# A change to a kernel

A Trainium2 kernel in raw Bass. Each change is traced through the code before it is run; then its result is given, and at the end why.

## The inputs

From the reference program:

~~~python
D_MODEL = 1024
BATCH = 1
SEQ = 1024
DEPTH = 1
DEC_BATCH = 8
DEC_SEQ = 1
PAST_LEN = 8192
PAGE_SIZE = 128
MIX_WIDTH = D_MODEL
HEAD_DIM = 64
RWKV_WIDTH = MIX_WIDTH // 2
RWKV_HEADS = RWKV_WIDTH // HEAD_DIM
RWKV_DECAY_LORA = 64
RWKV_A_LORA = 64
RWKV_GATE_LORA = 128
RWKV_GN_EPS = 64e-5
SWA_WIDTH = MIX_WIDTH - RWKV_WIDTH
SWA_HEADS = SWA_WIDTH // HEAD_DIM
SWA_KV_HEADS = 2
SWA_GROUP = SWA_HEADS // SWA_KV_HEADS
WINDOW = 128
ROPE_THETA = 10000.0
ATTN_SCALE = HEAD_DIM ** -0.5
D_FF = 2816
CONV_WIDTH = 3
NORM_EPS = 1e-6
MASK_VALUE = -1e30
RWKV_SIZES = (RWKV_WIDTH, RWKV_WIDTH, RWKV_WIDTH, RWKV_DECAY_LORA, RWKV_A_LORA, RWKV_GATE_LORA)
RWKV_COLS = sum(RWKV_SIZES)
SWA_SIZES = (SWA_WIDTH, SWA_KV_HEADS * HEAD_DIM, SWA_KV_HEADS * HEAD_DIM)
PROJ_COLS = RWKV_COLS + sum(SWA_SIZES)
kernel_name = 'hymba_rwkv7_swa_sink_convffn_step'
~~~

The reference program's inputs, by name, type and shape:

~~~text
x_prompt: float32 [1, 1024, 1024]
x_sample: float32 [8, 1, 1024]
state_rwkv_wkv: float32 [1, 8, 8, 64, 64]
state_rwkv_shift: float32 [1, 8, 1792]
cache_swa_k: float32 [1, 8, 128, 2, 64]
cache_swa_v: float32 [1, 8, 128, 2, 64]
state_ffn_conv: float32 [1, 8, 2, 5632]
c_prompt: float32 [1, 1024]
c_sample: float32 [8, 1024]
w_ada: float32 [1, 1024, 6144]
b_ada: float32 [1, 6144]
norm_pre_mix: float32 [1, 1024]
norm_post_mix: float32 [1, 1024]
norm_pre_ffn: float32 [1, 1024]
norm_post_ffn: float32 [1, 1024]
w_in: float32 [1, 1024, 2560]
rwkv_mu: float32 [1, 1792]
rwkv_w0: float32 [1, 512]
rwkv_w_up: float32 [1, 64, 512]
rwkv_a0: float32 [1, 512]
rwkv_a_up: float32 [1, 64, 512]
rwkv_g_up: float32 [1, 128, 512]
rwkv_k_k: float32 [1, 512]
rwkv_k_a: float32 [1, 512]
rwkv_r_k: float32 [1, 8, 64]
rwkv_ln_w: float32 [1, 512]
rwkv_ln_b: float32 [1, 512]
swa_sinks: float32 [1, 8]
w_out: float32 [1, 1024, 1024]
ffn_w_up: float32 [1, 1024, 5632]
ffn_conv_w: float32 [1, 3, 5632]
ffn_conv_b: float32 [1, 5632]
ffn_w_down: float32 [1, 2816, 1024]
~~~

## The kernel

This version passes the check below. Parts that the changes do not touch are left out, as marked.

~~~python
from contextlib import ExitStack
import numpy as np
import concourse.bass as bass
from concourse import mybir
F32 = mybir.dt.float32
F32R = mybir.dt.float32r
U32 = mybir.dt.uint32
BF16 = mybir.dt.bfloat16
ALU = mybir.AluOpType
ACT = mybir.ActivationFunctionType
AX = mybir.AxisListType
P = 128
D = 1024
KD = D // P
T = 1024
NS = 8
N = T + NS
# ... lines 18 to 24 left out
FC = FF // P
CW = 3
C = 64
NCH = T // C
NT = T // P
PW = N + 2
PO = 2
# ... lines 32 to 37 left out
BLK = 16
# ... lines 39 to 47 left out
def columns(table):
    at, n = {}, 0
    for name, width in table:
        at[name] = (n, n + width)
# ... lines 52 to 54 left out
PARAM_AT, PARAM_N = columns(PARAMS)
def build_program(nc, io):
    ctx = ExitStack()
    with ctx:
# ... lines 59 to 82 left out
        (PT,), REM = place([("PT", [P, PC, PW], F32)], PT0)
# ... lines 84 to 88 left out
        (S4, PR, VA, Kf, Vf, KTs, kvrow, sS, sP, sPT, mx, nm, sk, den, rd), at = place([
            ("S4", [P, 4, 4, 2 * P], F32), ("PR", [P, 2, 4, 2, P], F32),
            ("VA", [P, NT, P], F32), ("Kf", [P, NS, P], F32), ("Vf", [P, NS, P], F32), ("KTs", [P, NS, P], F32),
            ("kvrow", [NS, 2, P], F32), ("sS", [P, 64], F32), ("sP", [64, P], F32), ("sPT", [P, 64], F32),
            ("mx", [P, 4, 4], F32), ("nm", [P, 4, 4], F32), ("sk", [P, 4, 4], F32), ("den", [P, 4, 4], F32),
            ("rd", [P, 4, 4], F32)], REM)
# ... lines 95 to 97 left out
        (VJ, EB, VI, BN, KN, vTm, LT, MkT, DA, dtmp), at = place([
            ("VJ", [P, 2, NCH, C], F32), ("EB", [P, N + 64], F32), ("VI", [P, 2, NCH, C], F32), ("BN", [P, 2, NCH, C], F32),
            ("KN", [P, 2, NCH, C], F32), ("vTm", [P, NCH, C], F32), ("LT", [P, NCH, C], F32), ("MkT", [P, NCH, C], F32),
            ("DA", [P, BLK, BLK], F32), ("dtmp", [P, 64], F32)], REM)
        assert at <= RING - 3 * 4 * T
        (UNI, KB, Dm, DT, MP), at = place([
            ("UNI", [P, 7, NCH, C], F32), ("KB", [P, NCH, C], F32), ("Dm", [P, NCH, C], F32), ("DT", [P, NCH, C], F32),
            ("MP", [P, NCH, C], F32)], RING - 3 * 4 * T)
        Aff, R, Alpha = (UNI[:, 0], UNI[:, 4]), (UNI[:, 1], UNI[:, 3]), UNI[:, 2]
        AFF_R, READS = (UNI[:, 0:2], UNI[:, 3:5]), (UNI[:, 1:3], UNI[:, 2:4])
        ST, ET = UNI[:, 5], UNI[:, 6]
        VJ, VI, BN, KN, vTm, LT, MkT, KB, Dm, DT, MP = (x[:] for x in (VJ, VI, BN, KN, vTm, LT, MkT, KB, Dm, DT, MP))
        bT, NbT = (BN[:, 0], BN[:, 1]), (BN[:, 1], BN[:, 0])
        kTm, NkT = (KN[:, 0], KN[:, 1]), (KN[:, 1], KN[:, 0])
        Bx, Beta = EB[:, 0:N], EB[:, 0:T].rearrange("p (u c) -> p u c", c=C)
# ... lines 113 to 115 left out
        (TE, DW, SMP), at = place([("TE", [P, BLK, 32], F32), ("DW", [P, BLK, BLK], F32),
            ("SMP", [P, NJ, 6, NS], F32)], FB)
        keep = nc.alloc_sbuf_tensor_at("keep", [P, T], BF16, offset=base + at)
        (V6, V32, Osm, sa), at = place([
            ("V6", [P, 6, HD], F32), ("V32", [P, 32], F32), ("Osm", [P, 32], F32), ("sa", [P, 32], F32)], at)
# ... lines 121 to 124 left out
        F4, F3 = PT[:, 18, PO:PW], PT[:, 19, PO:PW]
# ... lines 126 to 145 left out
        ps = ctx.enter_context(nc.psum_tensor("ps", [P, 8, 512], F32))
# ... lines 147 to 165 left out
        ones, ident, bones = const("ones"), const("ident"), const("headsum")
        dve_step, act_step = sem("dve_step"), sem("act_step")
# ... lines 168 to 171 left out
        sq_ready, sumsq_ready, std_ready = sem("sq_ready"), sem("sumsq_ready"), sem("std_ready")
        sq_used = sem("sq_used")
        h_ready, h_hi, h_lo = sem("h_ready"), sem("h_hi"), sem("h_lo")
        w_hi, w_lo = sem("w_hi"), sem("w_lo")
        proj_ready, proj_out = sem("proj_ready"), sem("proj_out")
# ... lines 177 to 209 stand in the diff
            if j == 0:
                pieces = [x for x in pieces if x[0] not in of_chain]
            if j == NJ - 1:
                out, n = [], 0
                for x in pieces:
# ... lines 215 to 221 stand in the diff
                        out.append(x)
                assert n == SAMPLE_STEPS - 1
                pieces = out
            return pieces
        def half_count(j, half):
            return 2 * j + half + 1
        SIGNALS = {
            "unit_mm": {"values": ["p_values"], "p1a": ["p1a_mm"], "p1b": ["p1b_mm"], "p0": ["p0_mm"], "p2a": ["p2a_mm"],
                        "p2b": ["p2b_mm"], "W1": ["W1_mm"], "X": ["X_mm"], "J1": ["J1_mm"], "J2": ["J2_mm"], "J3": ["J3_mm"],
                        "Q": ["Q_mm"], "EO": ["EO_mm"], "AR": ["AR_mm"]},
            "unit_act": {"values": ["v_tokens"], "low": ["diag_out"], "p1b": ["bt_out"], "p0": ["at_out"], "p2b": ["kt_out"],
                         "W1": ["w1_out"], "spread": ["d_ready", "dt_ready"], "X": ["x_out"], "Q": ["q_out"],
                         "EO": ["e_out", "o_part"]},
            "unit_dve": {"low": ["md_out", "low_out"], "nbt": ["nbt_out"], "mnk": ["mkt_out", "nkt_out"],
# ... lines 236 to 242 stand in the diff
        COUNTS, HOME = {}, {}
        for group, told in SIGNALS.items():
            total = 0
            for j in range(-1, NJ + 1):
                for piece, x in order(j):
# ... lines 248 to 251 left out
        def signal(name):
            return s(HOME[name])
        def nth(name, count):
            return s(HOME[name]), COUNTS[name][count - 1]
# ... lines 256 to 267 left out
        def _(sp):
            def dma(dst, src, signal):
                return nc.sync.dma_start(dst, src).then_inc(signal, 16)
# ... lines 271 to 389 left out
        def _(pe):
# ... lines 391 to 468 left out
            def values(i):
# ... lines 470 to 498 left out
            def sample_attention(n):
# ... lines 500 to 513 left out
                elif n == 2:
                    pe.wait_ge(s("s_copied"), 1)
                    nc.tensor.transpose(ps[0:64, 0, 0:P], sS[:], ident).then_inc(s("s_turns"), 1)
                elif n == 3:
                    pe.wait_ge(s("s_probs"), 1)
                    nc.tensor.transpose(ps[:, 2, 0:64], sP[:], ident[0:64, 0:64]).then_inc(s("s_turns"), 1)
# ... lines 520 to 525 left out
                                                  start=True, stop=True)
                    mm.then_inc(s("s_valued"), 1)
                    pe.wait_ge(s("s_mixed"), 1)
            def by_head_sum(bank, src):
                for t in range(3):
# ... lines 531 to 549 stand in the diff
                    if j == 0:
                        pe.wait_ge(s("tanh_w"), 1)
                        pe.wait_ge(s("mixed"), NT)
                    else:
                        pe.wait_ge(*nth("v_tokens", j))
                    for t in range(3):
                        mm = nc.tensor.matmul(ps[:, 4 + t, 0:SL], lora[0:64, j * P:(j + 1) * P],
                                              PT[0:64, 12, PO + t * SL:PO + (t + 1) * SL], start=True, stop=True)
                    mm.then_inc(signal("p_decay"), 1)
                elif piece == "rate":
                    pe.wait_ge(*nth("sig_decay", j + 1))
                    for t in range(3):
                        mm = nc.tensor.matmul(ps[:, 4 + t, 0:SL], lora[64:P, j * P:(j + 1) * P],
                                              PT[64:P, 12, PO + t * SL:PO + (t + 1) * SL], start=True, stop=True)
                    mm.then_inc(signal("p_rate"), 1)
                elif piece == "norm":
                    pe.wait_ge(*nth("sig_rate", j + 1))
                    pe.wait_ge(*nth("k_square", j + 1))
                    by_head_sum(4, F3).then_inc(signal("p_norm"), 1)
                elif piece == "bonus":
                    pe.wait_ge(*nth("k_floor", j + 1))
                    pe.wait_ge(*nth("rkk", j + 1))
# ... lines 572 to 581 stand in the diff
                elif piece == "turn_sample":
                    pe.wait_ge(*nth("v_tokens", NJ))
                    pe.wait_ge(s("smp_ready"), NJ)
                    pe.wait_ge(*nth("exps", NJ))
                    for x in range(NJ):
                        mm = nc.tensor.transpose(ps[0:48, 6, x * P:(x + 1) * P], SMP[:, x].rearrange("p q b -> p (q b)"),
                                                 ident)
                    mm.then_inc(s("smp_turns"), 1)
                elif piece == "p1a":
                    if first:
                        pe.wait_ge(*nth("alpha", j + 1))
                        pe.wait_ge(*nth("beta", j + 1))
                        pe.wait_ge(*nth("ends_ready", j + 1))
                        if j >= 1:
# ... lines 596 to 658 stand in the diff
                    if j >= 1:
                        pe.wait_ge(s("o_done"), 2 * j)
                elif c == 1:
# ... lines 662 to 668 stand in the diff
                mm.then_inc(s("state_mm"), 1)
            def outer(j, half):
                if half == 0:
                    pe.wait_ge(s("state_ready"), NCH * (j + 1))
                else:
                    pe.wait_ge(s("o_done"), 2 * j + 1)
                for c in range(max(1, 8 * half), 8 * half + 8):
                    for h in HEADS:
                        mm = nc.tensor.matmul(ps[h, 7, c % 8 * C:c % 8 * C + C], ST[h, c - 1], R[j % 2][h, c],
                                              start=True, stop=True)
                mm.then_inc(s("outer_mm"), 1)
            for j in range(-1, NJ + 1):
                for piece, x in order(j):
                    if piece == "sample":
                        sample_attention(x)
                    elif piece == "chain":
                        chain(j - 1, x)
# ... lines 686 to 701 left out
            def gn_mean(j, bank):
                by_head_sum(bank, PT[:, 8 + j, PO:PW]).then_inc(s("gn_mean"), 1)
            def gn_var(j, bank):
                pe.wait_ge(s("gn_square"), j + 1)
                by_head_sum(bank, XG[j]).then_inc(s("gn_var"), 1)
# ... lines 707 to 834 left out
        def _(act):
# ... lines 836 to 840 left out
            def inverse_root(dst, src, bias, scale):
                link(nc.scalar.activation(dst, src, ACT.Ln, bias=bias, scale=scale))
                return nc.scalar.activation(dst, dst, ACT.Exp, scale=-0.5)
# ... lines 844 to 886 left out
            for n in range(2):
                act.wait_ge(s("v_turns"), n + 1)
                nc.scalar.activation(VA[:, 4 * n:4 * n + 4, :], ps[:, 6 + n, :].rearrange("p (i c) -> p i c", c=P),
                                     ACT.Copy).then_inc(s("v_turned"), 1)
            act.wait_ge(s("kvrow_turned"), 1)
            nc.scalar.activation(kvrow[:], ps[0:NS, 6, 0:2 * P].rearrange("p (i c) -> p i c", c=P),
                                 ACT.Copy).then_inc(s("kvrow_ready"), 1)
            def exps(u):
# ... lines 895 to 900 left out
                nc.scalar.activation(sk[:, u % 4, :], sk[:, u % 4, :], ACT.Exp).then_inc(s("exped"), 1)
            def move(u):
# ... lines 903 to 907 left out
                nc.scalar.activation(PR[:, u % 2, :, kt, :],
                                     ps[:, 4:6, :].rearrange("p b (j k c) -> p (b j) k c", k=2, c=P)[:, :, kt, :],
                                     ACT.Copy).then_inc(s("probs_turned"), 1)
            def mixed_out(i):
                act.wait_ge(s("valued"), i + 1)
                nc.scalar.activation(PT[:, 14:18, PO + i * P:PO + (i + 1) * P],
                                     ps[:, 6, :].rearrange("p (j c) -> p j c", c=P),
                                     ACT.Copy).then_inc(s("mixed"), 1)
# ... lines 916 to 926 left out
            def sample_attention(n):
                if n == 0:
                    act.wait_ge(s("sk_turns"), 1)
                    nc.scalar.activation(KTs[:], ps[:, 0:2, :].rearrange("p b (i c) -> p (b i) c", c=P),
                                         ACT.Copy).then_inc(s("sk_turned"), 1)
                elif n == 1:
                    act.wait_ge(s("s_scored"), 1)
                    nc.scalar.activation(sS[:].rearrange("p (b v g) -> p v b g", v=2, g=4),
                                         ps[:, 2:4, 0:32].rearrange("p v (b g) -> p v b g", g=4), ACT.Copy).then_inc(s("s_copied"), 1)
                elif n == 2:
                    act.wait_ge(s("s_maxed"), 1)
                    nc.scalar.activation(sP[:], sP[:], ACT.Exp, bias=nm[0:64, 0, 0:1], accum_out=den[0:64, 0, 0:1])
                    nc.scalar.activation(sk[0:64, 0, 0:1], sk[0:64, 0, 0:1], ACT.Exp).then_inc(s("s_exped"), 1)
                elif n == 3:
                    act.wait_ge(s("s_turns"), 2)
                    nc.scalar.activation(sPT[:], ps[:, 2, 0:64], ACT.Copy).then_inc(s("s_turned"), 1)
                elif n == 4:
                    act.wait_ge(s("s_valued"), 1)
                    nc.scalar.activation(PT[:, 14:18, PO + T:PW], ps[:, 1, 0:32].rearrange("p (b j) -> p j b", j=4),
                                         ACT.Copy).then_inc(s("s_mixed"), 1)
            def piece_of(piece, j, x):
                half = x // 2 if piece in QUARTERS else x
                par, n = j % 2, half_count(j, half)
                u = slice(8 * half, 8 * half + 8)
                side = const("side")
                if piece == "decay":
                    act.wait_ge(*nth("p_decay", j + 1))
                    if j >= 1:
                        act.wait_ge(*nth("exps", j))
                    nc.scalar.activation(slices(F0[:]), ps[:, 4:7, 0:SL], ACT.Sigmoid, bias=param("rwkv_w0", j)
                                         ).then_inc(signal("sig_decay"), 1)
                elif piece == "rate":
                    act.wait_ge(*nth("p_rate", j + 1))
                    if j >= 1:
                        act.wait_ge(*nth("beta", j))
                        act.wait_ge(*nth("alpha", j))
# ... lines 963 to 966 left out
                    nc.scalar.activation(slices(F1[:]), ps[:, 4:7, 0:SL], ACT.Sigmoid, bias=param("rwkv_a0", j)
                                         ).then_inc(signal("sig_rate"), 1)
                    nc.scalar.activation(F3, PT[:, 4 + j, PO:PW], ACT.Square, scale=param("rwkv_k_k", j)
                                         ).then_inc(signal("k_square"), 1)
                    act.wait_ge(*nth("sig_rate", j + 1))
                    nc.scalar.activation(F4, F1[:], ACT.Identity, bias=sc_mod[:, j:j + 1], scale=param("rwkv_k_a", j)
                                         ).then_inc(signal("k_rate"), 1)
                elif piece == "norm":
# ... lines 975 to 981 stand in the diff
                    if j >= 2:
                        act.wait_ge(s("outer_mm"), 2 * j - 2)
                    nc.scalar.activation(R[par].rearrange("p u c -> p (u c)"), F0[:, 0:T], ACT.Exp, scale=-KAPPA)
                    nc.scalar.activation(Bx[:, 0:T], F0[:, 0:T], ACT.Exp, scale=KAPPA)
                    nc.scalar.activation(SMP[:, j, 1, :], F0[:, T:N], ACT.Exp, scale=-KAPPA).then_inc(signal("exps"), 1)
                elif piece == "values":
# ... lines 988 to 995 stand in the diff
                elif piece == "low":
                    act.wait_ge(*nth("p1a_mm", n))
# ... lines 998 to 1015 stand in the diff
                        act.wait_ge(*nth(turned, j + 1))
                        nc.scalar.activation(dst[:, :, 0:32], src, ACT.Identity, scale=side[:, 0:1])
                        nc.scalar.activation(dst[:, :, 32:C], src, ACT.Identity, scale=side[:, 1:2]
# ... lines 1019 to 1025 stand in the diff
                                         ).then_inc(signal("q_out"), 1)
                elif piece == "EO":
                    act.wait_ge(*nth("EO_mm", n))
                    if j >= 1:
# ... lines 1030 to 1037 stand in the diff
                        sample_attention(x)
                    elif piece not in ("chain", "outer", "solve") and tells(piece, x):
                        piece_of(piece, j + 1 if piece in PREP else j, x)
            act.wait_ge(s("or_turns"), 1)
            nc.scalar.activation(PT[:, 8:12, PO + T:PW], ps[:, 5, 0:4 * NS].rearrange("p (j b) -> p j b", b=NS),
                                 ACT.Copy).then_inc(s("o_sample"), 1)
            def gn_square(j):
                act.wait_ge(s("centred"), j + 1)
                nc.scalar.activation(XG[j], PT[:, j, PO:PW], ACT.Square).then_inc(s("gn_square"), 1)
            def gn_log(j):
                act.wait_ge(s("gn_var"), j + 1)
                nc.scalar.activation(slices(XG[j]), ps[:, 0:3, 0:SL], ACT.Ln, bias=eps[:, 1:2], scale=1.0 / HD
                                     ).then_inc(s("gn_log"), 1)
            def gn_std(j):
                act.wait_ge(s("gn_log"), j + 1)
                nc.scalar.activation(XG[j], XG[j], ACT.Exp, scale=-0.5).then_inc(s("gn_std"), 1)
            def mix_hi(k, row, signal):
                nc.scalar.activation(XS[:, k, 0], PT[:, row, PO:PW], ACT.Copy).then_inc(s(signal), 1)
# ... lines 1056 to 1082 left out
            for n in range(KD):
# ... lines 1084 to 1089 left out
                nc.scalar.activation(slices(MO[:, n]), three(n % 2), ACT.Copy).then_inc(s("out_out"), 1)
            act.wait_ge(s("sq_total"), 1)
            inverse_root(slices(rsC[:]), three(0), eps[:, 0:1], 1.0 / D).then_inc(s("std2"), 1)
# ... lines 1093 to 1097 left out
            def w3(m_slot, in_count, used):
# ... lines 1099 to 1101 left out
                nc.scalar.activation(spl3[:, m_slot, 0], raw3[:, m_slot], ACT.Copy).then_inc(s("w3_hi"), 1)
# ... lines 1103 to 1105 left out
            inverse_root(slices(rsC[:]), three(1), eps[:, 0:1], 1.0 / D).then_inc(s("std2"), 1)
            for k in range(KD):
                act.wait_ge(s("h2_ready"), k + 1)
                nc.scalar.activation(XS[:, k, 0], MO[:, k], ACT.Copy).then_inc(s("h2_hi"), 1)
            def evac_up(c, chunk, job, bank_set, before):
# ... lines 1111 to 1115 left out
                nc.scalar.activation(slices(Z[:, c]), three(bank_set), ACT.Identity, bias=col(b, chunk),
                                     scale=col(a, chunk)).then_inc(s("up_out"), 1)
            def gate_up(pair, slot):
# ... lines 1119 to 1121 left out
                nc.scalar.activation(act2[:, slot, 0], G[:], ACT.Copy).then_inc(s("g_hi"), 1)
# ... lines 1123 to 1154 left out
            for t in range(3):
# ... lines 1156 to 1160 left out
                nc.scalar.activation(Z[:, 1, THIRDS[t]], ps[:, 3 + t, 0:SL], ACT.Identity,
                                     bias=col(PARAM_AT["ffn_conv_b"][0], 2 * FC - 1),
                                     scale=col(PARAM_AT["ffn_conv_w"][0] + 2 * 2 * FC, 2 * FC - 1)).then_inc(s("third_out"), 1)
# ... lines 1164 to 1181 left out
        def _(pool):
# ... lines 1183 to 1189 left out
            def small_copies(j):
                pool.wait_ge(*nth("kf", j + 1))
                pool.wait_ge(*nth("kk", j + 1))
                for n, src in ((0, F3), (2, F4), (3, F1), (4, PT[:, j, PO:PW]), (5, PT[:, 8 + j, PO:PW])):
                    ins = nc.gpsimd.tensor_copy(SMP[:, j, n, :], src[:, T:N])
# ... lines 1195 to 1201 left out
            def solve(j, part):
# ... lines 1203 to 1232 left out
            def scale(dst, src, by):
# ... lines 1234 to 1256 left out
        def _(dve):
# ... lines 1258 to 1286 left out
            for k in range(KD):
                ins = nc.vector.tensor_tensor(xT[:, k], xT[:, k], rs[:], ALU.mult)
# ... lines 1289 to 1297 left out
            def low(k):
# ... lines 1299 to 1383 left out
            nc.vector.tensor_scalar(sc_mod[:], params("rwkv_k_a"), -1.0, 1.0, ALU.mult, ALU.add).then_inc(s("sc_ready"), 1)
# ... lines 1385 to 1405 left out
            def piece_of(piece, j, x):
                half = x // 2 if piece in QUARTERS else x
                par, n = j % 2, half_count(j, half)
                r, k, v = (PT[:, c + j, PO:PW] for c in (0, 4, 8))
                u = slice(8 * half, 8 * half + 8)
                side, half_of = const("side"), const("half")
                if piece == "scan":
                    dve.wait_ge(*nth("sig_decay", j + 1))
                    if j == 0:
                        dve.wait_ge(s("sets"), 2)
                    nc.vector.tensor_tensor_scan(F0[:, 0:T], keep[:], F0[:, 0:T], 0.0, ALU.mult, ALU.add
                                                 ).then_inc(signal("scan"), 1)
                elif piece == "kf":
                    dve.wait_ge(*nth("k_rate", j + 1))
                    nc.vector.tensor_tensor(F4, F4, k, ALU.mult).then_inc(signal("kf"), 1)
                elif piece == "rkk":
                    dve.wait_ge(*nth("kf", j + 1))
                    if j == 0:
                        dve.wait_ge(s("mixed"), NT)
                    else:
                        dve.wait_ge(*nth("p1b_mm", 2 * j))
                    nc.vector.scalar_tensor_tensor(Bx, r, param("rwkv_r_k", j), F4, ALU.mult, ALU.mult
                                                   ).then_inc(signal("rkk"), 1)
                elif piece == "kk":
                    dve.wait_ge(*nth("k_norm", j + 1))
                    dve.wait_ge(*nth("k_rate", j + 1))
                    link(nc.vector.scalar_tensor_tensor(F3, k, param("rwkv_k_k", j), F3, ALU.mult, ALU.mult))
                    nc.vector.tensor_tensor(F1[:], F1[:], F3, ALU.mult).then_inc(signal("kk"), 1)
                elif piece == "bonus":
                    dve.wait_ge(*nth("p_bonus", j + 1))
                    nc.vector.tensor_tensor(slices(k), ps[:, 4:7, 0:SL], slices(v), ALU.mult).then_inc(signal("bonus"), 1)
                elif piece == "alpha":
                    dve.wait_ge(*nth("exps", j + 1))
                    if j >= 1:
                        dve.wait_ge(*nth("p2a_mm", 2 * j))
                    nc.vector.scalar_tensor_tensor(Alpha[:, :, 1:C], unit(F3)[:, :, 1:C], -1.0, R[par][:, :, 0:C - 1],
                                                   ALU.mult, ALU.mult)
                    nc.vector.tensor_scalar(Alpha[:, :, 0:1], unit(F3)[:, :, 0:1], -1.0, None, ALU.mult
                                            ).then_inc(signal("alpha"), 1)
# ... lines 1445 to 1451 stand in the diff
                    nc.vector.tensor_tensor(Beta, unit(F1), Beta, ALU.mult).then_inc(signal("beta"), 1)
                elif piece == "ends":
                    dve.wait_ge(*nth("alpha", j + 1))
                    dve.wait_ge(s("aff"), j + 1)
                    nc.vector.tensor_tensor(R[par], unit(r), R[par], ALU.mult).then_inc(signal("ends_ready"), 1)
                elif piece == "low":
# ... lines 1458 to 1460 left out
                    reads = two_wide(half)[:, :, 1 - par]
                    nc.vector.scalar_tensor_tensor(MdA[:, u], reads[:, :, 32:C], side[:, 1:2], MdA[:, u], ALU.mult, ALU.add
                                                   ).then_inc(signal("md_out"), 1)
                    nc.vector.tensor_tensor(LT[:, u], reads, all8(const("beyond")), ALU.mult).then_inc(signal("low_out"), 1)
                elif piece == "nbt":
                    nc.vector.tensor_tensor(NbT[par][:, u], two_wide(half)[:, :, par], all8(const("upto")), ALU.mult
                                            ).then_inc(signal("nbt_out"), 1)
                elif piece == "mnk":
                    dve.wait_ge(*nth("p2a_mm", n))
                    nc.vector.tensor_tensor(MkT[:, u], two_wide(half)[:, :, 1 - par], all8(const("after")), ALU.mult
                                            ).then_inc(signal("mkt_out"), 1)
                    nc.vector.tensor_tensor(NkT[par][:, u], two_wide(half)[:, :, par], all8(const("upto")), ALU.mult
                                            ).then_inc(signal("nkt_out"), 1)
# ... lines 1474 to 1487 left out
                elif piece == "spread":
                    done = D_STEPS - 4
                    for md, src, told in ((MdA, DW[:].rearrange("p r x -> p x r"), "d_turned"), (MdB, DW[:], "dt_turned")):
# ... lines 1491 to 1494 left out
                            nc.vector.tensor_scalar(TE[:, :, z * BLK:(z + 1) * BLK], src, half_of[:, z:z + 1], None, ALU.mult
                                                    ).then_inc(s("d_step"), 1)
                        done += 2
                        d_wait(j, done)
                        nc.vector.transpose(md.rearrange("p c (z y) -> p y z c", z=2), TE[:].rearrange("p q r -> p (q r)")
# ... lines 1500 to 1511 stand in the diff
                    dve.wait_ge(s("states_out"), 16 * j)
                nc.vector.tensor_copy(ST[:, c], ps[:, 7, 0:C]).then_inc(s("state_ready"), 1)
            def outer(j, half):
                first = C if half == 0 else 0
                dve.wait_ge(s("outer_mm"), half_count(j, half))
                dve.wait_ge(*nth("o_part", half_count(j, half)))
                o = PT[:, 8 + j, PO + 512 * half + first:PO + 512 * half + 512]
                nc.vector.tensor_tensor(o, ps[:, 7, first:512], o, ALU.add).then_inc(s("o_done"), 1)
# ... lines 1520 to 1523 left out
            def sample(n):
# ... lines 1525 to 1541 left out
                elif n == 8:
                    nc.vector.tensor_reduce(Osm[:], sTmp, AX.X, ALU.add).then_inc(s("sample_o"), 1)
# ... lines 1544 to 1557 left out
            def centre(j):
                dve.wait_ge(s("gn_mean"), j + 1)
                nc.vector.scalar_tensor_tensor(slices(PT[:, j, PO:PW]), three(min(j, 1)), -1.0 / HD,
                                               slices(PT[:, 8 + j, PO:PW]), ALU.mult, ALU.add).then_inc(s("centred"), 1)
# ... lines 1562 to 1772 left out
def _consts():
# ... lines 1774 to 1789 left out
    low = np.arange(BLK)[:, None] > np.arange(BLK)[None, :]
# ... lines 1791 to 1793 left out
    half = HD // 2
# ... lines 1795 to 1874 left out
~~~

## The check

Each version is built for the chip and then run in the instruction-level simulator with its race detector on. The run must end, and the outputs must be finite and agree with the reference within bounds. A version can fail by a data race, a semaphore race, a deadlock, NaN or inf, wrong values, a read of memory that it has not written, or a refusal by the build. The simulator fills memory that was never written with NaN and refuses most reads of bytes that still belong to an earlier tile.

## Change 1, to the kernel above

~~~diff
--- before.py
+++ after.py
@@ -177,33 +177,37 @@
         S = {}
         def two_wide(half):
             return ps[:, 2 * half:2 * half + 2, :].rearrange("p b (c x s) -> p (b c) x s", x=2, s=C)
-        def one_wide(bank):
-            return ps[:, bank, :].rearrange("p (c s) -> p c s", s=C)
+        def narrow(half, side):
+            return ps[:, 2 * half:2 * half + 2, 256 * side:256 * side + 256].rearrange("p z (u s) -> p z u s", s=C)
+        def by_parity(x):
+            return x.rearrange("p (z u) c -> p z u c", z=2)
+        def place_of(c):
+            return 8 * (c // 8) + 4 * (c % 2) + c % 8 // 2
+        def bank_of(c):
+            return 2 * (c // 8) + c % 2
         HEADS = (slice(0, HD), slice(HD, P))
         SAMPLE_STEPS = 9
-        PREP = ("decay", "rate", "norm", "kf", "rkk", "kk", "bonus", "scan", "exps", "alpha", "kappa", "beta",
+        PREP = ("decay", "rate", "norm", "root", "kf", "rkk", "kk", "bonus", "scan", "exps", "alpha", "kappa", "beta",
                 "ends")
         QUARTERS = ("p1a", "p2a", "Q", "EO", "AR")
-        ONCE = ("values", "p2b", "W1")
+        ONCE = ("values",)
         def tells(piece, x):
             return x % 2 == 1 if piece in QUARTERS + ONCE else True
         def order(j):
             if j < 0:
-                return [("decay", 0), ("sample", 0), ("rate", 0), ("sample", 1), ("norm", 0), ("sample", 2), ("kf", 0),
+                return [("decay", 0), ("sample", 0), ("rate", 0), ("sample", 1), ("norm", 0), ("root", 0), ("sample", 2), ("kf", 0),
                         ("rkk", 0), ("sample", 3), ("kk", 0), ("bonus", 0), ("sample", 4), ("scan", 0), ("exps", 0),
                         ("alpha", 0), ("kappa", 0), ("beta", 0), ("ends", 0)]
-            def quarters(name):
-                return [(name, x) for x in range(4)]
-            pieces = [("p1a", 0), ("chain", 0), ("p1a", 1), ("chain", 1), ("p1a", 2), ("low", 0), ("chain", 2), ("p1a", 3),
-                      ("chain", 3), ("nbt", 0), ("values", 0), ("chain", 4), ("low", 1), ("values", 1), ("turn", 0),
-                      ("chain", 5), ("p1b", 0), ("turn", 1), ("solve", 0), ("chain", 6), ("p0", 0), ("nbt", 1), ("chain", 7),
-                      ("p1b", 1), ("chain", 8), ("p0", 1), ("decay", 0), ("chain", 9), ("p2a", 0), ("chain", 10),
-                      ("p2a", 1), ("rate", 0), ("chain", 11), ("p2a", 2), ("mnk", 0), ("chain", 12), ("p2a", 3), ("chain", 13),
-                      ("kf", 0), ("norm", 0), ("chain", 14), ("p2b", 0), ("mnk", 1), ("chain", 15), ("p2b", 1), ("outer", 0),
-                      ("W1", 0), ("W1", 1), ("spread", 0), ("outer", 1), ("rkk", 0), ("scan", 0), ("X", 0), ("X", 1),
-                      ("J1", 0), ("J1", 1), ("kk", 0), ("bonus", 0), ("J2", 0), ("J2", 1), ("J3", 0), ("J3", 1), ("exps", 0),
-                      ("Q", 0), ("Q", 1), ("alpha", 0), ("Q", 2), ("Q", 3), ("kappa", 0), ("beta", 0)]
-            pieces += quarters("EO") + [("ends", 0)] + quarters("AR")
+            pieces = [("p1a", 0), ("p1a", 1), ("chain", 0), ("p1a", 2), ("low", 0), ("chain", 1), ("p1a", 3), ("chain", 2),
+                      ("nbt", 0), ("values", 0), ("chain", 3), ("low", 1), ("values", 1), ("turn", 0), ("chain", 4),
+                      ("p1b", 0), ("p0", 0), ("chain", 5), ("turn", 1), ("solve", 0), ("nbt", 1), ("chain", 6), ("p1b", 1),
+                      ("p0", 1), ("chain", 7), ("decay", 0), ("p2a", 0), ("p2a", 1), ("chain", 8), ("mnk", 0), ("p2a", 2),
+                      ("p2a", 3), ("chain", 9), ("mnk", 1), ("p2b", 0), ("chain", 10), ("p2b", 1), ("scan", 0), ("chain", 11),
+                      ("W1", 0), ("W1", 1), ("chain", 12), ("spread", 0), ("rate", 0), ("chain", 13), ("kf", 0), ("chain", 14),
+                      ("X", 0), ("X", 1), ("chain", 15), ("norm", 0), ("J1", 0), ("J1", 1), ("outer", 0), ("rkk", 0),
+                      ("J2", 0), ("J2", 1), ("outer", 1), ("bonus", 0), ("J3", 0), ("J3", 1), ("root", 0), ("Q", 0), ("Q", 1),
+                      ("kk", 0), ("exps", 0), ("Q", 2), ("Q", 3), ("alpha", 0), ("kappa", 0), ("EO", 0), ("EO", 1), ("EO", 2),
+                      ("beta", 0), ("EO", 3), ("ends", 0), ("AR", 0), ("AR", 1), ("AR", 2), ("AR", 3)]
             of_chain = ("chain", "outer")
             if j == NJ:
                 return [x for x in pieces if x[0] in of_chain]
@@ -215,7 +219,7 @@
                     if x == ("chain", 7):
                         out.append(("turn_sample", 0))
                     if x[0] in PREP:
-                        if x[0] not in ("decay", "rate", "scan", "bonus", "norm"):
+                        if x[0] not in ("decay", "rate", "scan", "bonus", "norm", "root"):
                             out.append(("update", n))
                             n += 1
                     else:
@@ -236,7 +240,7 @@
                          "spread": ["d_turned", "dt_turned"], "J1": ["j1_out"], "J2": ["j2_out"], "J3": ["j3_out"],
                          "AR": ["ar_out"]},
             "prep_mm": {"decay": ["p_decay"], "rate": ["p_rate"], "norm": ["p_norm"], "bonus": ["p_bonus"]},
-            "prep_act": {"decay": ["sig_decay"], "rate": ["sig_rate", "k_square", "k_rate"], "norm": ["k_floor", "k_norm"],
+            "prep_act": {"decay": ["sig_decay"], "rate": ["sig_rate", "k_square", "k_rate"], "norm": ["k_floor", "k_log"], "root": ["k_norm"],
                          "exps": ["exps"]},
             "prep_dve": {"scan": ["scan"], "kf": ["kf"], "rkk": ["rkk"], "kk": ["kk"], "bonus": ["bonus"],
                          "alpha": ["alpha"], "kappa": ["kappa"], "beta": ["beta"], "ends": ["ends_ready"]}}
@@ -531,19 +535,21 @@
                     mm = nc.tensor.matmul(ps[:, bank + t, 0:SL], bones, src[:, t * SL:(t + 1) * SL],
                                           start=True, stop=True)
                 return mm
+            def at_place(x):
+                return lambda h, c: x[h, place_of(c)]
             def piece_of(piece, j, x):
                 half = x // 2 if piece in QUARTERS else x
                 first = x % 2 == 0 or piece not in QUARTERS
                 par, n = j % 2, half_count(j, half)
-                def unit_product(first_bank, stationary, moving):
-                    per = 4 if piece in QUARTERS else 8
-                    for c in range(per * x, per * x + per):
-                        for h in HEADS:
-                            m = moving(h, c)
+                chunks = range(4 * x, 4 * x + 4) if piece in QUARTERS else range(8 * x, 8 * x + 8)
+                def unit_product(side, stationary, moving, crossed):
+                    for c in chunks:
+                        for g in range(2):
+                            m = moving(HEADS[g], c)
                             w = m.shape[1] * (m.shape[2] if len(m.shape) == 3 else 1)
-                            at = c % per * w
-                            mm = nc.tensor.matmul(ps[h, first_bank + c % 8 // per, at:at + w], stationary[h, c], m,
-                                                  start=True, stop=True)
+                            at = 256 * side + c % 8 // 2 * w
+                            mm = nc.tensor.matmul(ps[HEADS[g ^ (crossed and c % 2)], bank_of(c), at:at + w],
+                                                  stationary(HEADS[g], c), m, start=True, stop=True)
                     if tells(piece, x):
                         mm.then_inc(signal(piece + "_mm"), 1)
                 if piece == "decay":
@@ -572,10 +578,10 @@
                     by_head_sum(4, Bx).then_inc(signal("p_bonus"), 1)
                 elif piece == "values":
                     pe.wait_ge(*nth("bonus", j + 1))
-                    for c in range(8 * x, 8 * x + 8):
-                        for h in HEADS:
-                            mm = nc.tensor.matmul(ps[h, 4 + c // 8, (c % 8) * C:(c % 8 + 1) * C],
-                                                  PT[h, 8 + j, PO + c * C:PO + (c + 1) * C], ident[h, h],
+                    for c in chunks:
+                        for g in range(2):
+                            mm = nc.tensor.matmul(ps[HEADS[g ^ c % 2], 4 + c % 2, c // 2 * C:c // 2 * C + C],
+                                                  PT[HEADS[g], 8 + j, PO + c * C:PO + (c + 1) * C], ident[HEADS[g], HEADS[g]],
                                                   start=True, stop=True)
                     if tells(piece, x):
                         mm.then_inc(signal("p_values"), 1)
@@ -596,63 +602,61 @@
                             pe.wait_ge(*nth("ar_out", n - 2))
                         else:
                             pe.wait_ge(s("s_mixed"), 1)
-                    unit_product(2 * half, Beta, lambda h, c: READS[par][h, :, c])
+                    unit_product(0, lambda h, c: Beta[h, c], lambda h, c: READS[par][h, :, c], 1)
                 elif piece == "p1b":
                     pe.wait_ge(s("aff"), j + 1)
                     pe.wait_ge(*nth("low_out", n))
                     pe.wait_ge(*nth("nbt_out", n))
-                    unit_product(2 * half, Beta, lambda h, c: Aff[par][h, c])
+                    unit_product(0, lambda h, c: Beta[h, c], lambda h, c: Aff[par][h, c], 1)
                 elif piece == "p0":
-                    unit_product(2 * half + 1, Alpha, lambda h, c: ident[h, h])
+                    unit_product(1, lambda h, c: Alpha[h, c], lambda h, c: ident[h, h], 1)
                 elif piece == "p2a":
                     if first:
                         pe.wait_ge(*nth("kappa", j + 1))
                         pe.wait_ge(*nth("bt_out", n))
                         pe.wait_ge(*nth("at_out", n))
-                    unit_product(2 * half, KB, lambda h, c: READS[par][h, :, c])
+                    unit_product(0, lambda h, c: KB[h, c], lambda h, c: READS[par][h, :, c], 1)
                 elif piece == "p2b":
-                    pe.wait_ge(*nth("nkt_out", 2 * j + 1))
-                    unit_product(half, KB, lambda h, c: Aff[par][h, c])
+                    pe.wait_ge(*nth("nkt_out", n))
+                    unit_product(0, lambda h, c: KB[h, c], lambda h, c: Aff[par][h, c], 1)
                 elif piece == "W1":
-                    pe.wait_ge(*nth("nkt_out", 2 * j + 2))
+                    pe.wait_ge(*nth("kt_out", n))
                     pe.wait_ge(*nth("v_tokens", j + 1))
-                    unit_product(2 + half, MkT, lambda h, c: vTm[h, c])
+                    unit_product(1, at_place(MkT), at_place(vTm), 0)
                 elif piece == "X":
-                    pe.wait_ge(*nth("kt_out", j + 1))
+                    pe.wait_ge(*nth("w1_out", n))
                     pe.wait_ge(*nth("d_ready", j + 1))
-                    unit_product(half, LT, lambda h, c: Dm[h, c])
+                    unit_product(0, at_place(LT), at_place(Dm), 0)
                 elif piece == "J1":
-                    pe.wait_ge(*nth("w1_out", j + 1))
                     pe.wait_ge(*nth("dt_ready", j + 1))
                     pe.wait_ge(*nth("x_out", n))
-                    unit_product(2 + half, MP, lambda h, c: DT[h, c])
+                    unit_product(1, at_place(MP), at_place(DT), 0)
                 elif piece == "J2":
                     pe.wait_ge(*nth("j1_out", n))
-                    unit_product(half, MP, lambda h, c: LT[h, c])
+                    unit_product(0, at_place(MP), at_place(LT), 0)
                 elif piece == "J3":
                     pe.wait_ge(*nth("j2_out", n))
-                    unit_product(2 + half, MP, lambda h, c: MkT[h, c])
+                    unit_product(1, at_place(MP), at_place(MkT), 0)
                 elif piece == "Q":
                     if first:
-                        pe.wait_ge(*nth("j2_out", 2 * j + 2))
                         pe.wait_ge(*nth("j3_out", n))
-                    unit_product(2 * half, LT, lambda h, c: VI[h, :, c])
+                    unit_product(0, at_place(LT), lambda h, c: VI[h, :, place_of(c)], 0)
                 elif piece == "EO":
                     if first:
                         pe.wait_ge(*nth("q_out", n))
-                    for c in range(4 * x, 4 * x + 4):
-                        out = slice(c % 4 * P, c % 4 * P + P)
-                        for h in HEADS:
-                            nc.tensor.matmul(ps[h, 2 * half + c % 8 // 4, out], VJ[h, 1, c], BN[h, :, c], start=True, stop=False)
-                        for h in HEADS:
-                            mm = nc.tensor.matmul(ps[h, 2 * half + c % 8 // 4, out], vTm[h, c], KN[h, :, c],
-                                                  start=False, stop=True)
+                    for first_c in chunks[::2]:
+                        for term, (stat, mov) in enumerate(((VJ[:, 1], BN), (vTm, KN))):
+                            for c in (first_c, first_c + 1):
+                                for g in range(2):
+                                    mm = nc.tensor.matmul(ps[HEADS[g ^ c % 2], bank_of(c), c % 8 // 2 * P:c % 8 // 2 * P + P],
+                                                          stat[HEADS[g], place_of(c)], mov[HEADS[g], :, place_of(c)],
+                                                          start=(term == 0), stop=(term == 1))
                     if tells(piece, x):
                         mm.then_inc(signal("EO_mm"), 1)
                 elif piece == "AR":
                     if first:
                         pe.wait_ge(*nth("o_part", n))
-                    unit_product(2 * half, VJ[:, 0], lambda h, c: BN[h, :, c])
+                    unit_product(0, at_place(VJ[:, 0]), lambda h, c: BN[h, :, place_of(c)], 1)
             def chain(j, c):
                 if c == 0:
                     pe.wait_ge(*nth("e_out", 2 * j + 2))
@@ -662,7 +666,7 @@
                     pe.wait_ge(*nth("ar_out", 2 * j + 2))
                 pe.wait_ge(s("state_ready"), NCH * j + c)
                 for h in HEADS:
-                    mm = nc.tensor.matmul(ps[h, 7, 0:C], ET[h, c], ident[h, h], start=True, stop=(c == 0))
+                    mm = nc.tensor.matmul(ps[h, 7, 0:C], ET[h, place_of(c)], ident[h, h], start=True, stop=(c == 0))
                 if c >= 1:
                     for h in HEADS:
                         mm = nc.tensor.matmul(ps[h, 7, 0:C], Aff[j % 2][h, c], ST[h, c - 1], start=False, stop=True)
@@ -975,7 +979,10 @@
                     act.wait_ge(*nth("p_norm", j + 1))
                     nc.scalar.activation(slices(F3), ps[:, 4:7, 0:SL], ACT.Relu, bias=eps[:, 3:4]).then_inc(signal("k_floor"), 1)
                     act.wait_ge(*nth("k_floor", j + 1))
-                    inverse_root(F3, F3, eps[:, 2:3], 1.0).then_inc(signal("k_norm"), 1)
+                    nc.scalar.activation(F3, F3, ACT.Ln, bias=eps[:, 2:3], scale=1.0).then_inc(signal("k_log"), 1)
+                elif piece == "root":
+                    act.wait_ge(*nth("k_log", j + 1))
+                    nc.scalar.activation(F3, F3, ACT.Exp, scale=-0.5).then_inc(signal("k_norm"), 1)
                 elif piece == "exps":
                     act.wait_ge(*nth("scan", j + 1))
                     act.wait_ge(*nth("p_bonus", j + 1))
@@ -988,8 +995,8 @@
                     act.wait_ge(*nth("p_values", j + 1))
                     if j >= 1:
                         act.wait_ge(*nth("EO_mm", 2 * j))
-                    nc.scalar.activation(vTm, ps[:, 4:6, :].rearrange("p b (i c) -> p (b i) c", c=C),
-                                         ACT.Copy).then_inc(signal("v_tokens"), 1)
+                    nc.scalar.activation(vTm.rearrange("p (e z u) c -> p z e (u c)", e=2, z=2),
+                                         ps[:, 4:6, :].rearrange("p z (e x) -> p z e x", e=2), ACT.Copy).then_inc(signal("v_tokens"), 1)
                 elif piece == "turn_sample":
                     act.wait_ge(s("smp_turns"), 1)
                     nc.scalar.activation(SM48, ps[0:48, 6, :], ACT.Copy).then_inc(s("sm48_ready"), 1)
@@ -998,18 +1005,18 @@
                     nc.scalar.activation(MdA[:, u], two_wide(half)[:, :, 1 - par, 0:32], ACT.Identity, scale=side[:, 0:1]
                                          ).then_inc(signal("diag_out"), 1)
                 elif piece == "p1b":
-                    act.wait_ge(*nth("p1b_mm", n))
-                    nc.scalar.activation(bT[par][:, u], one_wide(2 * half), ACT.Copy).then_inc(signal("bt_out"), 1)
+                    act.wait_ge(*nth("p0_mm", n))
+                    nc.scalar.activation(by_parity(bT[par][:, u]), narrow(half, 0), ACT.Copy).then_inc(signal("bt_out"), 1)
                 elif piece == "p0":
                     act.wait_ge(*nth("p0_mm", n))
-                    nc.scalar.activation(VI[:, 0, u], one_wide(2 * half + 1), ACT.Copy).then_inc(signal("at_out"), 1)
+                    nc.scalar.activation(by_parity(VI[:, 0, u]), narrow(half, 1), ACT.Copy).then_inc(signal("at_out"), 1)
                 elif piece == "p2b":
-                    act.wait_ge(*nth("p2b_mm", j + 1))
-                    nc.scalar.activation(kTm[par], ps[:, 0:2, :].rearrange("p b (c s) -> p (b c) s", s=C), ACT.Copy
+                    act.wait_ge(*nth("p2b_mm", n))
+                    nc.scalar.activation(by_parity(kTm[par][:, u]), narrow(half, 0), ACT.Copy
                                          ).then_inc(signal("kt_out"), 1)
                 elif piece == "W1":
-                    act.wait_ge(*nth("W1_mm", j + 1))
-                    nc.scalar.activation(VI[:, 1], ps[:, 2:4, :].rearrange("p b (c s) -> p (b c) s", s=C), ACT.Copy
+                    act.wait_ge(*nth("W1_mm", n))
+                    nc.scalar.activation(by_parity(VI[:, 1, u]), narrow(half, 1), ACT.Copy
                                          ).then_inc(signal("w1_out"), 1)
                 elif piece == "spread":
                     for dst, src, turned, told in ((Dm, MdA, "d_turned", "d_ready"), (DT, MdB, "dt_turned", "dt_ready")):
@@ -1019,7 +1026,7 @@
                                              ).then_inc(signal(told), 1)
                 elif piece == "X":
                     act.wait_ge(*nth("X_mm", n))
-                    nc.scalar.activation(MP[:, u], one_wide(half), ACT.Copy).then_inc(signal("x_out"), 1)
+                    nc.scalar.activation(by_parity(MP[:, u]), narrow(half, 0), ACT.Copy).then_inc(signal("x_out"), 1)
                 elif piece == "Q":
                     act.wait_ge(*nth("Q_mm", n))
                     nc.scalar.activation(VJ[:, :, u].rearrange("p x u c -> p u x c"), two_wide(half), ACT.Copy
@@ -1030,8 +1037,8 @@
                         act.wait_ge(s("state_mm"), NCH * j)
                     out = two_wide(half)
                     nc.scalar.activation(ET[:, u], out[:, :, par], ACT.Copy).then_inc(signal("e_out"), 1)
-                    o = PT[:, 8 + j, PO + half * 512:PO + half * 512 + 512].rearrange("p (u c) -> p u c", c=C)
-                    nc.scalar.activation(o, out[:, :, 1 - par], ACT.Copy).then_inc(signal("o_part"), 1)
+                    o = PT[:, 8 + j, PO + half * 512:PO + half * 512 + 512].rearrange("p (u z c) -> p z u c", z=2, c=C)
+                    nc.scalar.activation(o, by_parity(out[:, :, 1 - par]), ACT.Copy).then_inc(signal("o_part"), 1)
             for j in range(-1, NJ + 1):
                 for piece, x in order(j):
                     if piece == "sample":
@@ -1445,7 +1452,7 @@
                 elif piece == "kappa":
                     dve.wait_ge(*nth("exps", j + 1))
                     if j >= 1:
-                        dve.wait_ge(*nth("p2b_mm", j))
+                        dve.wait_ge(*nth("p2b_mm", 2 * j))
                     nc.vector.tensor_tensor(KB, unit(F4), Beta, ALU.mult).then_inc(signal("kappa"), 1)
                 elif piece == "beta":
                     dve.wait_ge(*nth("kappa", j + 1))
@@ -1500,12 +1507,15 @@
                                             ).then_inc(signal(told), 1)
                 elif piece in ("J1", "J2", "J3"):
                     dve.wait_ge(*nth(piece + "_mm", n))
-                    nc.vector.tensor_tensor((MkT if piece == "J2" else LT)[:, u], one_wide(half + (0 if piece == "J2" else 2)),
-                                            DT[:, u], ALU.add).then_inc(signal(piece.lower() + "_out"), 1)
+                    nc.vector.tensor_tensor(by_parity((MkT if piece == "J2" else LT)[:, u]), narrow(half, int(piece != "J2")),
+                                            by_parity(DT[:, u]), ALU.add).then_inc(signal(piece.lower() + "_out"), 1)
                 elif piece == "AR":
                     dve.wait_ge(*nth("AR_mm", n))
-                    dst = AFF_R[par][:, :, u].rearrange("p x u c -> p u x c")
-                    nc.vector.tensor_tensor(dst, two_wide(half), dst, ALU.add).then_inc(signal("ar_out"), 1)
+                    for z in range(2):
+                        dst = AFF_R[par][:, :, 8 * half + z:8 * half + 8:2].rearrange("p x u c -> p u x c")
+                        ins = nc.vector.tensor_tensor(dst, ps[:, 2 * half + z, :].rearrange("p (u x s) -> p u x s", x=2, s=C), dst,
+                                                      ALU.add)
+                    ins.then_inc(signal("ar_out"), 1)
             def chain(j, c):
                 dve.wait_ge(s("state_mm"), j * NCH + c + 1)
                 if c == 0 and j >= 1:
~~~

### Trace

1. Hunks in order.
- Helpers: `two_wide` stays. `narrow`, `by_parity`, `place_of` and `bank_of` put even and odd chunks in separate banks. `ONCE` loses p2b and W1, and the piece list is reordered with a new `root`.
- Update filter: `root` is excluded.
- `SIGNALS`: `k_norm` moves to `root`, and `k_log` is new.
- PE: `unit_product` gets side and crossed, banks 0-3. `values` uses banks 4-5. Waits of p2b, W1, X, J1, Q, EO and AR change, and the chain reads `ET` at `place_of(c)`.
- ACT: norm is split. Evacuations of `vTm`, `BN`, `VI`, `KN`, `MP` and `o` change.
- DVE: `kappa` waits `p2b_mm` at 2j. J1-J3 and AR evacuations change.

2. Does the new placement keep chunks and heads together? Chunk 0 has bank 0, place 0. Chunk 3 has bank 1, place 5, column slot 1. Chunk 15 has bank 3, place 15, slot 3. `two_wide(half)` enumerates bank then slot, so it yields place order. Crossed products swap heads for odd c. W1, X, J1-J3 and Q stay inside the swapped layout, and EO and AR swap back. `ET` is in place order and the chain reads it so. `o` and `AFF_R` go back to natural order through `(u z c)` and `8 * half + z::2`. `vTm` is split `(e z u)`, and c//2 = 4e + u in bank 4+z, which agrees. The layout closes.

3. Can two row tiles write one bank and quadrant together, which the Trainium skill's PSUM page says raises a collision? Crossed writes map row g to column g in even banks and to 1-g in odd ones, one row tile per quadrant. The pattern changes at p2b to W1, where W1 waits `kt_out` n, and at Q to EO, where EO waits `q_out` n. In EO each start write for chunks c and c+1 is followed by its accumulation in a different bank for each parity, before another start there. It closes.

4. Reader and PE in one bank: p1b's evacuation waits `p0_mm` n, and PE issues p0 directly after p1b. p2a waits `bt_out` and `at_out`; p2b waits `nkt_out` n; X waits `w1_out` n; J1 waits `x_out` n; J2, J3 and Q follow `j1_out`, `j2_out` and `j3_out` n. Each half owns banks 2·half and 2·half+1, so Q's dropped wait on `j2_out` 2j+2 is not needed. Safe.

5. Counts: p2b and W1 now tell twice a unit; ACT waits n, `kappa` waits 2j. In the last unit the updates are kf, rkk, kk, exps, alpha, kappa, beta and ends: 8, equal to `SAMPLE_STEPS - 1`. The assertion holds.

6. Deadlock: DVE reaches `kf` before chain 14, and PE issued rate before chain 13. `spread` precedes chain 13 on DVE, and PE's chain 13 needs only chain 12's state. `exps` needs `outer_mm` 2j-2, and both outers precede it. No cycle appears in the printed lines; the pool's loop is left out.

7. Does the reordering of the preparation keep its data flow? DVE piece `bonus` runs `tensor_tensor(slices(k), ps[:, 4:7, 0:SL], slices(v), ALU.mult)`, which overwrites k = `PT[:, 4 + j, PO:PW]`. Piece `kk` runs `scalar_tensor_tensor(F3, k, param("rwkv_k_k", j), F3, ...)`, which reads that k. The initial list (j = -1) has kk, then bonus. The old steady list had `("kk", 0), ("bonus", 0)`. The new one has `("bonus", 0), ("J3", 0), ("J3", 1), ("root", 0), ("Q", 0), ("Q", 1), ("kk", 0)`. So from the iteration of unit 0, which prepares unit 1, `kk` takes bonus times v instead of the key. The normalised key in F3, and with it F1, Alpha and Beta, is wrong.

8. Is that read at least ordered after the write? Between them DVE waits for `J3_mm`, then for `k_norm` and `k_rate`. `J3_mm` rests on `j2_out`, and J2's evacuation stands before `bonus` on DVE. `k_norm` comes from `root`, which waits `k_log`, then `k_floor`, `p_norm`, `sig_rate` and `k_square`; none rests on `bonus`. The `bonus` signal is waited only by PE `values` of the next unit. The Trainium skill's Vector engine page says that DRAIN does not make a same-engine read after write safe and that a semaphore is the ordering. It also measured one intervening operation hiding the fault on silicon, but a detector that goes by waits has no edge here. The kernel itself waits on its own DVE signals for such pairs: `rkk` on `kf`, and `link` inside `kk`.

9. A second place: `alpha` reads F3, written by `kk`. In the new list no DVE piece stands between them. `alpha` waits `exps`, which rests on `scan`, `p_bonus` and `outer_mm`; `scan` and `rkk` both precede `kk`. ACT's earlier Q evacuations rest on `j3_out`, also before `kk`. Formerly `J3_mm`, through `j2_out` issued after `kk`, supplied that order. It is now missing, and the read comes directly behind the write. This pair is unordered too.

10. Weighing: layout, banks, counts and queues close. Moving `bonus` ahead of `kk` spoils the value on every schedule, and it leaves a read after write without a wait; `kk` to `alpha` leaves another. The race detector works while the program runs, before outputs are compared, so a data race is the likely first report. Wrong values is the alternative if it orders same-engine accesses by program order.

Verdict before the run: it fails with a data race (chance of passing: 3 in 100).

### Result

The version failed with a data race.

~~~text
RaceCondition: Single-core race (core 0)
READ(PT_64) without proper synchronization with prior op WRITE(PT_64) which is DVE instruction #318, but this READ is only synchronized with DVE instructions through #317.
Prior Instruction I-9489 : DVE TensorTensor wait:S[prep_mm]>=8 out=[dt.float32@PT_64_set+5172:[[20680, 128], [1, 1032]]] in=[dt.float32@ps_set+2048:[[4096, 128], [512, 3], [1, 344]], dt.float32@PT_64_set+9308:[[20680, 128], [1, 1032]]] op=AluOpType.mult  update:S[prep_dve]++1
Current Instruction I-9496 : DVE TensorScalarPtr wait:S[prep_act]>=12 out=[dt.float32@PT_64_set+19648:[[20680, 128], [1, 1032]]] in=[dt.float32@PT_64_set+5172:[[20680, 128], [1, 1032]], dt.float32@par_51_set+103:[[307, 128], [1, 1]], dt.float32@PT_64_set+19648:[[20680, 128], [1, 1032]]] op0=AluOpType.mult reverse0=False op1=AluOpType.mult reverse1=False apply_transpose=False is_tensor_scalar_addr=False is_scalar_tensor_tensor=True is_tensor_tensor_scan=False negate_second_output=False  update:S[dve_step]++1
~~~

## Trying a fix

Steps 7 and 8 found it: instruction #318 (I-9489) is DVE `bonus` writing PT_64+5172 after `prep_mm` 8, and I-9496 is `kk` reading that key. `kk` must come first in the steady list. Step 9's `alpha` also gets a wait on `kk`, since nothing but perhaps `link` orders F3.

~~~diff
--- before.py
+++ after.py
@@ -206,6 +206,6 @@
                       ("W1", 0), ("W1", 1), ("chain", 12), ("spread", 0), ("rate", 0), ("chain", 13), ("kf", 0), ("chain", 14),
                       ("X", 0), ("X", 1), ("chain", 15), ("norm", 0), ("J1", 0), ("J1", 1), ("outer", 0), ("rkk", 0),
-                      ("J2", 0), ("J2", 1), ("outer", 1), ("bonus", 0), ("J3", 0), ("J3", 1), ("root", 0), ("Q", 0), ("Q", 1),
-                      ("kk", 0), ("exps", 0), ("Q", 2), ("Q", 3), ("alpha", 0), ("kappa", 0), ("EO", 0), ("EO", 1), ("EO", 2),
+                      ("J2", 0), ("J2", 1), ("outer", 1), ("J3", 0), ("J3", 1), ("root", 0), ("Q", 0), ("Q", 1),
+                      ("kk", 0), ("bonus", 0), ("exps", 0), ("Q", 2), ("Q", 3), ("alpha", 0), ("kappa", 0), ("EO", 0), ("EO", 1), ("EO", 2),
                       ("beta", 0), ("EO", 3), ("ends", 0), ("AR", 0), ("AR", 1), ("AR", 2), ("AR", 3)]
             of_chain = ("chain", "outer")
@@ -1443,4 +1443,5 @@
                     nc.vector.tensor_tensor(slices(k), ps[:, 4:7, 0:SL], slices(v), ALU.mult).then_inc(signal("bonus"), 1)
                 elif piece == "alpha":
+                    dve.wait_ge(*nth("kk", j + 1))
                     dve.wait_ge(*nth("exps", j + 1))
                     if j >= 1:
~~~

`kk` now reads the key before `bonus` replaces it, the pair's order in the kernel that passed. `COUNTS` follows `order`, and `bonus` adds no update, so eight remain. PE `bonus` rests on `k_floor` and `rkk`, both issued earlier, and ACT `exps` still follows it, so no cycle appears. The added wait names an increment already issued on DVE. The remaining risk is a second fault in the new bank layout or the left-out solve that the first race hid. Chance of passing: 80 in 100.

The patched version passed the check.

The run confirms that the patched version passes the whole check; it was not run on a chip. Moving `("bonus", 0)` behind `("kk", 0)` cures the fault. It gives up the early place of `bonus` ahead of `J3`, `root` and the first `Q` pieces. The wait in `alpha` was not tested alone and likely adds more order than needed, since the left-out `link` very likely orders F3 already. The printed lines show no other place to mend.

## Why change 1 failed

The rule, from the message, is that a DVE read needs synchronization with the earlier DVE write; queue order is not enough. Before the change the steady list had `kk` directly before `bonus`, so the key was read before it was replaced. A wait alone would have left `kk` with the wrong value.

A chip would be harmed (not run): in queue order `kk` takes bonus times v for the key.

The trace in hindsight. Its forecast was right. Steps 7 and 8 decided the case, and both hold.

Step 1 is wrong on one point: the waits of EO (`q_out`) and AR (`o_part`) do not change in the diff; those of p2b, W1, X, J1 and Q do.

Step 9 is very likely false where it says "This pair is unordered too", and so is step 10 where it repeats that `kk` to `alpha` leaves another. Step 9 is also wrong that the read comes directly behind the write, since the F1 multiply of `kk` stands between them. F3 is written inside `link(...)`, and the second instruction of `kk` reads it before `alpha` does. The body of `link` is left out, but `kk` has the same two instructions in the kernel that passed, so the write is very likely waited for there. The patched version adds a wait at `alpha`, so its run does not test `alpha` without that wait.

The patched version ran to its end, so the pool's loop that step 6 left open closes no cycle with the patched list.

To carry over. When a piece list is reordered, check for each piece that overwrites a row which other pieces read, as `bonus` does with `k`, that every reader of the old value still comes before it, in the steady list as well as in the first one. Where a reader is meant to take the new value, check that a wait orders it after the write, on the same engine too.
